# Load order in the projection phase; copying turned probabilities out of PSUM, and the SiLU steps, in the attention phase

A Trainium2 kernel in raw Bass, reviewed for correctness before it was run.

## The reference

~~~python
import jax, jax.numpy as jnp
from jax import lax
import numpy as np
D_MODEL = 1024
BATCH = 1
SEQ = 1024
DEPTH = 1
DEC_BATCH = 1
DEC_SEQ = 64
PAST_LEN = 128
CHUNK = 64
D_MIX = D_MODEL
D_ATTN = D_MIX // 2
D_CONV = D_MIX - D_ATTN
HEAD_DIM = 64
N_HEADS = D_ATTN // HEAD_DIM
CONV_WIDTH = 31
CONV_STATE = CONV_WIDTH - 1
Q_BLOCK = 128
PEER_HEADS = 8
PEER_NKEYS = 128
PEER_EXPERTS = PEER_NKEYS * PEER_NKEYS
PEER_QDIM = 256
PEER_HALF = PEER_QDIM // 2
PEER_TOPK = 16
PEER_TOK_BLOCK = 128
D_IN_PROJ = 3 * D_ATTN + N_HEADS + 2 * D_CONV
RMS_EPS = 1e-6
LN_EPS = 1e-5
kernel_name = 'hymba_conformer_fox_peer_stream_step'
def rms_norm(x, g):
    xf = x.astype(jnp.float32)
    y = xf * lax.rsqrt(jnp.mean(xf * xf, axis=-1, keepdims=True) + RMS_EPS)
    return (y * g.astype(jnp.float32)).astype(x.dtype)
def layer_norm(x, g, b):
    xf = x.astype(jnp.float32)
    mu = jnp.mean(xf, axis=-1, keepdims=True)
    xc = xf - mu
    var = jnp.mean(xc * xc, axis=-1, keepdims=True)
    y = xc * lax.rsqrt(var + LN_EPS) * g.astype(jnp.float32) + b.astype(jnp.float32)
    return y.astype(x.dtype)
def fox_attention(q, k, v, logf, k_past, v_past, logf_past):
    B, T, H, Dh = q.shape
    P = k_past.shape[1]
    L = P + T
    k_all = jnp.concatenate([k_past, k], axis=1).astype(jnp.float32)
    v_all = jnp.concatenate([v_past, v], axis=1).astype(jnp.float32)
    c_all = jnp.cumsum(jnp.concatenate([logf_past, logf], axis=1).astype(jnp.float32), axis=1)
    c_k = jnp.transpose(c_all, (0, 2, 1))
    key_pos = jnp.arange(L)
    qb = Q_BLOCK if T % Q_BLOCK == 0 else T
    nb = T // qb
    scale = HEAD_DIM ** -0.5
    q_blocks = jnp.transpose((q.astype(jnp.float32) * scale).reshape(B, nb, qb, H, Dh), (1, 0, 2, 3, 4))
    cq_blocks = jnp.transpose(c_all[:, P:].reshape(B, nb, qb, H), (1, 0, 3, 2))
    qpos_blocks = (P + jnp.arange(T)).reshape(nb, qb)
    def one_block(args):
        q_blk, cq, qpos = args
        s = jnp.einsum('bqhd,bkhd->bhqk', q_blk, k_all)
        s = s + cq[..., :, None] - c_k[:, :, None, :]
        s = jnp.where(key_pos[None, None, None, :] <= qpos[None, None, :, None], s, -jnp.inf)
        p = jax.nn.softmax(s, axis=-1)
        return jnp.einsum('bhqk,bkhd->bqhd', p, v_all)
    o = lax.map(one_block, (q_blocks, cq_blocks, qpos_blocks))
    return jnp.transpose(o, (1, 0, 2, 3, 4)).reshape(B, T, H * Dh).astype(q.dtype)
def conv_module(a, gate, conv_past, w_dw, b_dw, ln_g, ln_b):
    u = a * jax.nn.sigmoid(gate)
    u_full = jnp.concatenate([conv_past.astype(u.dtype), u], axis=1)
    y = lax.conv_general_dilated(u_full, w_dw[:, None, :].astype(u.dtype), window_strides=(1,),
                                 padding='VALID', dimension_numbers=('NWC', 'WIO', 'NWC'),
                                 feature_group_count=u.shape[-1])
    y = layer_norm(y + b_dw, ln_g, ln_b)
    return jax.nn.silu(y), u_full[:, -CONV_STATE:]
def peer_ffn(x, w_pq, sub_keys, u_emb, v_emb):
    B, T, D = x.shape
    n = B * T
    pad = (-n) % PEER_TOK_BLOCK
    xt = jnp.pad(x.reshape(n, D), ((0, pad), (0, 0)))
    nb = xt.shape[0] // PEER_TOK_BLOCK
    keys = sub_keys.astype(jnp.float32)
    def block(xb):
        t = xb.shape[0]
        q = (xb @ w_pq).astype(jnp.float32).reshape(t, PEER_HEADS, 2, PEER_HALF)
        s = jnp.einsum('thpd,phkd->thpk', q, keys)
        top_s, top_i = lax.top_k(s, PEER_TOPK)
        cand_s = (top_s[:, :, 0, :, None] + top_s[:, :, 1, None, :]).reshape(t, PEER_HEADS, PEER_TOPK * PEER_TOPK)
        cand_i = (top_i[:, :, 0, :, None] * PEER_NKEYS + top_i[:, :, 1, None, :]).reshape(t, PEER_HEADS, PEER_TOPK * PEER_TOPK)
        best_s, best_j = lax.top_k(cand_s, PEER_TOPK)
        expert = jnp.take_along_axis(cand_i, best_j, axis=-1)
        g = jax.nn.softmax(best_s, axis=-1)
        h = jnp.einsum('td,thkd->thk', xb, u_emb[expert])
        act = (g * jax.nn.gelu(h.astype(jnp.float32), approximate=False)).astype(xb.dtype)
        return jnp.einsum('thk,thkd->td', act, v_emb[expert])
    out = lax.map(block, xt.reshape(nb, PEER_TOK_BLOCK, D))
    return out.reshape(nb * PEER_TOK_BLOCK, D)[:n].reshape(B, T, D)
def hybrid_layer(x, k_past, v_past, logf_past, conv_past, g_mix, w_in, b_f, w_dw, b_dw, ln_g, ln_b,
                 w_out, g_ffn, w_pq, sub_keys, u_emb, v_emb):
    B, T, _ = x.shape
    h = rms_norm(x, g_mix)
    z = h @ w_in
    o1 = D_ATTN; o2 = 2 * D_ATTN; o3 = 3 * D_ATTN; o4 = o3 + N_HEADS; o5 = o4 + D_CONV
    q, k, v, f_logit, a, gate = jnp.split(z, [o1, o2, o3, o4, o5], axis=-1)
    q = q.reshape(B, T, N_HEADS, HEAD_DIM)
    k = k.reshape(B, T, N_HEADS, HEAD_DIM)
    v = v.reshape(B, T, N_HEADS, HEAD_DIM)
    logf = jax.nn.log_sigmoid((f_logit + b_f).astype(jnp.float32))
    attn = fox_attention(q, k, v, logf, k_past, v_past, logf_past)
    conv, conv_state = conv_module(a, gate, conv_past, w_dw, b_dw, ln_g, ln_b)
    x = x + jnp.concatenate([attn, conv], axis=-1) @ w_out
    x = x + peer_ffn(rms_norm(x, g_ffn), w_pq, sub_keys, u_emb, v_emb)
    return x, k, v, logf.astype(x.dtype), conv_state
def setup_inputs(seed: int = 0) -> dict:
    key = jax.random.key(seed)
    ks = jax.random.split(key, 24)
    f32 = jnp.float32
    nrm = lambda i, shape, s: jax.random.normal(ks[i], shape, f32) * s
    return {
        'x_prompt': nrm(0, (BATCH, SEQ, D_MODEL), 1.0),
        'x_sample': nrm(1, (DEC_BATCH, DEC_SEQ, D_MODEL), 1.0),
        'cache_k': nrm(2, (DEPTH, DEC_BATCH, PAST_LEN, N_HEADS, HEAD_DIM), 1.0),
        'cache_v': nrm(3, (DEPTH, DEC_BATCH, PAST_LEN, N_HEADS, HEAD_DIM), 1.0),
        'cache_logf': jax.nn.log_sigmoid(3.0 + nrm(4, (DEPTH, DEC_BATCH, PAST_LEN, N_HEADS), 0.5)),
        'state_conv': nrm(5, (DEPTH, DEC_BATCH, CONV_STATE, D_CONV), 0.5),
        'g_mix': 1.0 + nrm(6, (DEPTH, D_MODEL), 0.01),
        'w_in': nrm(7, (DEPTH, D_MODEL, D_IN_PROJ), D_MODEL ** -0.5),
        'b_f': 3.0 + nrm(8, (DEPTH, N_HEADS), 0.5),
        'w_dw': nrm(9, (DEPTH, CONV_WIDTH, D_CONV), CONV_WIDTH ** -0.5),
        'b_dw': nrm(10, (DEPTH, D_CONV), 0.01),
        'ln_g': 1.0 + nrm(11, (DEPTH, D_CONV), 0.01),
        'ln_b': nrm(12, (DEPTH, D_CONV), 0.01),
        'w_out': nrm(13, (DEPTH, D_MIX, D_MODEL), D_MIX ** -0.5),
        'g_ffn': 1.0 + nrm(14, (DEPTH, D_MODEL), 0.01),
        'w_pq': nrm(15, (DEPTH, D_MODEL, PEER_HEADS * PEER_QDIM), D_MODEL ** -0.5),
        'sub_keys': nrm(16, (DEPTH, 2, PEER_HEADS, PEER_NKEYS, PEER_HALF), PEER_HALF ** -0.5),
        'u_emb': nrm(17, (DEPTH, PEER_EXPERTS, D_MODEL), D_MODEL ** -0.5),
        'v_emb': nrm(18, (DEPTH, PEER_EXPERTS, D_MODEL), PEER_HEADS ** -0.5),
        'g_final': 1.0 + nrm(19, (D_MODEL,), 0.01),
    }
def reference(x_prompt, x_sample, cache_k, cache_v, cache_logf, state_conv, g_mix, w_in, b_f, w_dw, b_dw,
              ln_g, ln_b, w_out, g_ffn, w_pq, sub_keys, u_emb, v_emb, g_final):
    xp, xs = x_prompt, x_sample
    bp = xp.shape[0]
    kp_l, vp_l, fp_l, cp_l, ks_l, vs_l, fs_l, cs_l = [], [], [], [], [], [], [], []
    for l in range(DEPTH):
        w = (g_mix[l], w_in[l], b_f[l], w_dw[l], b_dw[l], ln_g[l], ln_b[l], w_out[l], g_ffn[l],
             w_pq[l], sub_keys[l], u_emb[l], v_emb[l])
        empty_kv = jnp.zeros((bp, 0, N_HEADS, HEAD_DIM), xp.dtype)
        empty_f = jnp.zeros((bp, 0, N_HEADS), jnp.float32)
        zero_conv = jnp.zeros((bp, CONV_STATE, D_CONV), xp.dtype)
        xp, kp, vp, fp, cp = hybrid_layer(xp, empty_kv, empty_kv, empty_f, zero_conv, *w)
        xs, ks_, vs_, fs_, cs_ = hybrid_layer(xs, cache_k[l], cache_v[l], cache_logf[l], state_conv[l], *w)
        kp_l.append(kp); vp_l.append(vp); fp_l.append(fp); cp_l.append(cp)
        ks_l.append(ks_); vs_l.append(vs_); fs_l.append(fs_); cs_l.append(cs_)
    y_prompt = rms_norm(xp, g_final)
    y_sample = rms_norm(xs, g_final)
    return (y_prompt, y_sample,
            jnp.stack(kp_l), jnp.stack(vp_l), jnp.stack(fp_l), jnp.stack(cp_l),
            jnp.stack(ks_l), jnp.stack(vs_l), jnp.stack(fs_l), jnp.stack(cs_l))
_drawn_inputs = setup_inputs
def setup_inputs(seed=0):
    import zlib
    import numpy as np
    out = dict(_drawn_inputs(seed))
    spreads = {}
    factors = {'cache_logf': 178.624,
     'g_mix': 4.077,
     'b_dw': 11.899,
     'ln_g': 25.58,
     'ln_b': 26.133,
     'g_ffn': 17.059,
     'g_final': 181.68,
     'cache_k': 3.908,
     'cache_v': 3.18}
    for name, (base, spread) in spreads.items():
        noise = np.random.default_rng([zlib.crc32(name.encode()), seed]).standard_normal(out[name].shape)
        drawn = base * np.exp(spread * noise) if base else spread * noise
        out[name] = __import__('jax').numpy.asarray(drawn.astype(out[name].dtype))
    for name, factor in factors.items():
        out[name] = (out[name] * factor).astype(out[name].dtype)
    return out
~~~

## The kernel before

This version passed the check below.

Parts that the change does not touch are left out, as marked.

~~~python
from contextlib import ExitStack
import numpy as np
import concourse.bass as bass
from concourse import mybir
F32 = mybir.dt.float32
U32 = mybir.dt.uint32
ALU = mybir.AluOpType
ACT = mybir.ActivationFunctionType
AX = mybir.AxisListType
P = 128
BANK = 512
MASKED = -1e30
RMS_EPS = 1e-6
LN_EPS = 1e-5
LEAST = -87.0
class Named:
    pass
class Chain:
    def __init__(self, eng, sem, base=0, held=None):
        self.eng, self.sem, self.base, self.n, self.held = eng, sem, base, 0, held
    def wait(self, sem, value):
        self.eng.wait_ge(sem, value)
        if self.held is not None:
            self.eng.sem_inc(self.held, 1)
    def link(self, ins):
        ins.then_inc(self.sem, 1)
        self.n += 1
# ... lines 28 to 57 left out
def build(nc, x_prompt, x_sample, cache_k, cache_v, cache_logf, state_conv, g_mix, w_in, b_f, w_dw, b_dw,
# ... lines 59 to 68 left out
    d.x1 = nc.dram_tensor("x1_rows", (P, s.D), F32, kind="Internal").ap()
    d.xn2 = nc.dram_tensor("xn2_rows", (P, s.D), F32, kind="Internal").ap()
    d.catT = nc.dram_tensor("cat_turned", (s.NB + 1, P, s.DCH, P), F32, kind="Internal").ap()
    with ExitStack() as ctx:
        g = Named()
        g.ident = ctx.enter_context(nc.sbuf_tensor("ident", [P, P], F32))
        g.neg_half = ctx.enter_context(nc.sbuf_tensor("neg_half", [P, 1], F32))
        g.w_out = ctx.enter_context(nc.sbuf_tensor("w_out_sb", [P, s.DCH, s.D], F32))
        g.ps = ctx.enter_context(nc.psum_tensor("ps", [P, 8, BANK], F32))
        g.cat_stored = [ctx.enter_context(nc.semaphore(f"cat_stored{i}")) for i in range(2)]
# ... lines 79 to 83 left out
def caches(nc, s, ctx):
    c = Named()
    def sb(name, shape):
        return ctx.enter_context(nc.sbuf_tensor(name, shape, F32))
# ... lines 88 to 95 left out
    c.k_stored, c.v_stored, c.misc_stored = (ctx.enter_context(nc.semaphore(n)) for n in ("k_stored", "v_stored", "misc_stored"))
# ... lines 97 to 99 left out
def phase_a(nc, s, d, g, c):
    with ExitStack() as ctx:
        def sb(name, shape):
            return ctx.enter_context(nc.sbuf_tensor(name, shape, F32))
        def sem(name):
            return ctx.enter_context(nc.semaphore(name))
        COLS = {}
# ... lines 107 to 110 left out
        ORDER = ("gate", "a", "f", "k", "q", "v")
        NPROJ = len(ORDER)
        HALO = s.TAPS - 1
        NVEC = s.DCH + 3 * s.CCH
        low, low_at = g.w_out[:, :, :].rearrange("p c n -> p (c n)"), [0]
        def below(width, rows=P):
            low_at[0] += width
            assert low_at[0] <= s.DCH * s.D
# ... lines 119 to 128 left out
        V_HIGH = s.DCH - 2
# ... lines 130 to 185 left out
        BLOCKS = s.NB + 1
        HB, GATE, A_, F_, Q_, K_, V_ = 0, 2, 3, 4, 5, 6, 7
        PARTS = [(slice(x * s.TS, (x + 1) * s.TS), slice(x * (BANK // 2), (x + 1) * (BANK // 2))) for x in range(2)]
        assert s.DA == s.DC == BANK
        BANK_OF = {"gate": GATE, "a": A_, "f": F_, "q": Q_, "k": K_, "v": V_}
        KTB, UTB = 2, 0
        PAST = 1
        block = ctx.enter_context(nc.Block())
        @block.sync
        def _(sp):
            sp.dma_start(x[:, :], d.x_prompt[0, 0:P, :]).then_inc(x_here, 16)
            sp.dma_start(vecs[0:s.DCH, :], d.g_mix[0].rearrange("(c p) -> c p", p=P)).then_inc(small_here, 16)
            for i, v in enumerate((d.b_dw, d.ln_g, d.ln_b)):
                lo = s.DCH + i * s.CCH
                sp.dma_start(vecs[lo:lo + s.CCH, :], v[0].rearrange("(c p) -> c p", p=P)).then_inc(small_here, 16)
            w_rows = d.w_in[0].rearrange("(c p) n -> p c n", p=P)
            def load_weights(name):
                lo, width = COLS[name]
                if name == "v":
                    sp.dma_start(w_v[:, :, :], w_rows[:, 0:V_HIGH, lo:lo + width]).then_inc(w_here[name], 16)
                    sp.dma_start(w_v_low, w_rows[:, V_HIGH:s.DCH, lo:lo + width]).then_inc(w_here[name], 16)
                else:
                    to = lo - s.DA if lo > COLS["v"][0] else lo
                    sp.dma_start(w_in[:, :, to:to + width], w_rows[:, :, lo:lo + width]).then_inc(w_here[name], 16)
            load_weights(ORDER[0])
            sp.dma_start(taps[:, :], d.w_dw[0]).then_inc(small_here, 16)
            sp.dma_start(state[:, :], d.state_conv[0, 0]).then_inc(small_here, 16)
            sp.dma_start(bf[:, :], d.b_f[0].partition_broadcast(P)).then_inc(small_here, 16)
            sp.dma_start(k_aug[:, :, 0:s.HD], d.cache_k[0, 0]).then_inc(past_here, 16)
            sp.dma_start(logf_past[:, :], d.cache_logf[0, 0]).then_inc(past_here, 16)
            sp.dma_start(c.values[:, s.NB, :], d.cache_v[0, 0].rearrange("t h e -> t (h e)")).then_inc(past_here, 16)
            for name in ORDER[1:]:
                load_weights(name)
            def stores(b, kb, k_out, v_out, rows):
                sp.wait_ge(k_ready, b + 2)
                sp.dma_start(k_out, k_aug[0:rows, :, 0:s.HD]).then_inc(k_stored, 16)
                sp.wait_ge(v_ready, b + 2)
                sp.dma_start(v_out, c.values[0:rows, kb, :]).then_inc(v_stored, 16)
            def prompt_stores(b):
                if isinstance(b, int):
                    v = c.values[:, b, :]
                else:
                    v = c.values[:, bass.ds(b, 1), :].rearrange("p a n -> p (a n)")
                sp.wait_ge(k_ready, b + 2)
# ... lines 230 to 244 left out
            stores(s.NB, s.SAMPLE_KB, d.k_sample[0, 0], d.v_sample[0, 0].rearrange("t h e -> t (h e)"), s.TS)
            sp.wait_ge(u_ready, 1 + BLOCKS)
            for rows, cols in PARTS:
                sp.dma_start(d.conv_sample[0, 0][:, cols], u[rows.stop - HALO:rows.stop, cols]).then_inc(misc_stored, 16)
            sp.wait_ge(logf_ready, 1 + 2 * BLOCKS)
            sp.dma_start(d.logf_prompt[0, 0].rearrange("(b p) h -> p b h", p=P), logfs[:, 0:s.NB, :]).then_inc(misc_stored, 16)
            sp.dma_start(d.logf_sample[0, 0], logfs[0:s.TS, s.NB, :]).then_inc(misc_stored, 16)
        @block.gpsimd
        def _(pool):
# ... lines 254 to 264 left out
            SETUP_LINKS = chain.n
            pool.wait_ge(consts, 3)
            LINKS = 3
# ... lines 268 to 285 left out
            pool.wait_ge(rstd_ready, 1)
            nc.gpsimd.tensor_scalar(k_aug[:, :, s.HD], cum_past[:, :], -1.0, None, ALU.mult).then_inc(kaug_ready, 1)
            pool.wait_ge(kaug_ready, 1)
            with pool.Fori(0, s.NB) as b:
# ... lines 290 to 297 left out
        def _(act):
# ... lines 299 to 372 left out
            SETUP_LINKS, LINKS = chain.n, 2
# ... lines 374 to 449 left out
        def _(dve):
# ... lines 451 to 457 left out
            def gated(b, rows, dst, sample=False):
# ... lines 459 to 466 left out
                dve.wait_ge(proj_psum, NPROJ * b + 3)
                nc.vector.tensor_tensor(out=z[:, :], in0=ps[:, F_, 0:s.H], in1=bf[:, :], op=ALU.add).then_inc(z_ready, 1)
                dve.wait_ge(uT_psum, b + 1)
                if sample:
# ... lines 471 to 476 left out
                ins.then_inc(uT_ready, 1)
            def convolved(b, y_of, at=None, then=None):
                dve.wait_ge(uT_ready, b + 2)
                for j in range(s.TAPS):
# ... lines 481 to 496 left out
            SETUP_LINKS, LINKS = chain.n, s.TAPS * s.CCH + 1
# ... lines 498 to 510 left out
def phase_b(nc, s, d, g, c):
    with ExitStack() as ctx:
        def sb(name, shape):
            return ctx.enter_context(nc.sbuf_tensor(name, shape, F32))
        def sem(name):
            return ctx.enter_context(nc.semaphore(name))
        HALF = BANK // P
        assert s.CCH == 4 and s.DA == BANK and s.H == 8
        w_out = g.w_out
        mask = sb("mask", [P, P])
        qT = sb("qT_b", [s.HD + 1, 2, s.H, P])
        scores = sb("scores", [P, 4 * BANK])
        probs = sb("probs", [P, 4 * BANK])
        probsT = sb("probsT", [P, 4, 2 * BANK])
        top = sb("row_max", [P, s.H])
        ntop = sb("neg_row_max", [P, s.H])
# ... lines 527 to 532 left out
        z = sb("z_b", [P, s.DC])
        gate = sb("silu_gate", [P, s.CCH, P])
        yn = sb("yn_b", [P, s.CCH, P])
        catT = sb("catT", [P, 2, s.DCH, P])
        x1 = sb("x1_b", [P, s.D])
        xn = sb("xn_b", [P, s.D])
        gf = sb("g_ffn_rows", [P, s.D])
        rms = sb("rms_b", [P, 3])
        tapped = sb("tapped", [P, s.CCH, s.TS])
        w_here, x_here, gf_here = sem("w_here_b"), sem("x_here_b"), sem("gf_here")
        ones_ready, zeros_ready, mask_ready = sem("ones_ready"), sem("zeros_ready"), sem("mask_ready")
        qT_psum, qT_ready = sem("qT_psum"), sem("qT_ready")
        s_psum, top_ready, p_ready, pn_ready = sem("s_psum"), sem("top_ready"), sem("p_ready"), sem("pn_ready")
        pT_psum, pTa_ready, pTd_ready, pv_psum = sem("pT_psum"), sem("pTa_ready"), sem("pTd_ready"), sem("pv_psum")
        y_psum, mv_ready, lnr_ready, z_ready = sem("y_psum"), sem("mv_ready"), sem("lnr_ready"), sem("z_ready_b")
        zT_psum, yn_ready, held_ready, gate_ready, conv_ready = (
            sem("zT_psum"), sem("yn_ready"), sem("held_ready"), sem("gate_ready"), sem("conv_ready"))
        oT_ready, cat_stored = sem("oT_ready"), g.cat_stored
        x1_psum, x1_ready, ss_ready, rms_ready, xn_ready = (
            sem("x1_psum"), sem("x1_ready"), sem("ss_ready"), sem("rms_ready_b"), sem("xn_ready_b"))
        x1_stored, xn_stored = sem("x1_stored"), sem("xn_stored")
        dve_chain, pool_chain = sem("dve_chain_b"), sem("pool_chain_b")
        taps_done = sem("taps_done")
        TAPS_A_BLOCK = s.TAPS // (s.NB - 1) + 1
        ps = g.ps
        S_, PT_, O_, T_ = 0, 4, 6, 7
        H = s.H
        BLOCKS = s.NB + 1
        HEADS = H * BLOCKS
        flat_scores = ps[:, S_:S_ + 4, :].rearrange("p a n -> p (a n)")
        flat_turned = ps[:, PT_:PT_ + 2, :].rearrange("p a n -> p (a n)")
        def keys_of(n):
            b = n // H
            return (b + 1, 0) if b < s.NB else (2, s.NB)
        def wide(n):
            return keys_of(n)[0] > HALF
        def units(n):
            return {n % 4} if not wide(n) else {2 * (n % 2), 2 * (n % 2) + 1}
        def turned_units(n):
            return {n % 2} if not wide(n) else {0, 1}
        def at(n):
            return min(units(n)) * BANK
        def turned_at(n):
            return min(turned_units(n)) * BANK
        def weighed_before(n):
            return max(n - n % 2 - 2, 0)
        def heads_before(n, places):
            return max([m + 1 for m in range(n) if places(m) & places(n)], default=0)
        def wide_before(n):
            return sum(wide(m) for m in range(n))
        def ahead(n):
            far = n + 3
            near = n < 0 or not wide(n)
            return min(far if near and not wide(min(far, HEADS - 1)) else n + 2, HEADS - 1)
        def conv_at(b, head):
            return head if b < s.NB else head - 2
        block = ctx.enter_context(nc.Block())
        @block.sync
        def _(sp):
            sp.dma_start(x1[:, :], d.x_prompt[0, 0:P, :]).then_inc(x_here, 16)
            sp.dma_start(gf[:, :], d.g_ffn[0].partition_broadcast(P)).then_inc(gf_here, 16)
            sp.wait_ge(c.k_stored, 16 * (1 + BLOCKS))
            sp.wait_ge(c.v_stored, 16 * BLOCKS)
            sp.wait_ge(c.misc_stored, 80)
            sp.dma_start(w_out[:, :, :], d.w_out[0].rearrange("(c p) n -> p c n", p=P)).then_inc(w_here, 16)
            for b in range(BLOCKS):
                sp.wait_ge(conv_ready, b + 1)
                sp.wait_ge(oT_ready, b + 1)
                sp.dma_start(d.catT[b], catT[:, b % 2, :, :]).then_inc(cat_stored[b % 2], 16)
                if b == 3:
                    sp.wait_ge(x1_ready, 2)
# ... lines 604 to 609 left out
        def _(pool):
            chain = Chain(pool, pool_chain)
            def tap(j):
                y = c.convT[:, :, s.NB * P:s.NB * P + s.TS]
                chain.link(nc.gpsimd.tensor_tensor(out=tapped[:, :, :], in0=c.uT[:, :, j:j + s.TS],
                                                   in1=c.tapsT[:, :, j:j + 1].broadcast_to([P, s.CCH, s.TS]), op=ALU.mult))
                before = c.b_dw.unsqueeze(2).broadcast_to([P, s.CCH, s.TS]) if j == 0 else y
                ins = nc.gpsimd.tensor_tensor(out=y, in0=tapped[:, :, :], in1=before, op=ALU.add)
                if j + 1 < s.TAPS:
                    chain.link(ins)
# ... lines 620 to 624 left out
            for b in range(BLOCKS):
# ... lines 626 to 628 left out
                if b == 3:
                    pool.wait_ge(ss_ready, 1)
                    chain.link(nc.gpsimd.tensor_scalar(rms[:, 1:2], rms[:, 0:1], 1.0 / s.D, RMS_EPS, ALU.mult, ALU.add))
                    nc.gpsimd.tensor_tensor(out=rms[:, 2:3], in0=rms[:, 1:2], in1=g.neg_half[:, :], op=ALU.pow).then_inc(rms_ready, 1)
                if b < s.NB:
                    for j in range(b * TAPS_A_BLOCK, min((b + 1) * TAPS_A_BLOCK, s.TAPS)):
                        tap(j)
        @block.tensor
        def _(pe):
# ... lines 638 to 642 left out
            def scores_of(n):
                b, h = n // H, n % H
                nkb, kb0 = keys_of(n)
                if h == 0:
                    pe.wait_ge(qT_ready, 2 * (b + 1))
                if heads_before(n, units):
                    pe.wait_ge(top_ready, heads_before(n, units))
                for lo in range(0, nkb * P, BANK):
                    hi = min(lo + BANK, nkb * P)
                    pe.matmul(flat_scores[:, at(n) + lo:at(n) + hi], qT[:, b % 2, h, :],
                              c.keysT[:, h, kb0 * P + lo:kb0 * P + hi], start=True, stop=hi != nkb * P)
                lo = at(n) + (nkb - 1) * P
                if n == 0:
                    pe.wait_ge(mask_ready, 1)
                pe.matmul(flat_scores[:, lo:lo + P], g.ident[:, :], mask[:, :], start=False, stop=True).then_inc(s_psum, 1)
            def turn_probs(n):
                pe.wait_ge(pn_ready, n + 1)
                before = heads_before(n, turned_units)
                if before:
                    pe.wait_ge(pTa_ready, before)
                if wide_before(before):
                    pe.wait_ge(pTd_ready, wide_before(before))
                for i in range(keys_of(n)[0]):
                    ins = pe.transpose(flat_turned[:, turned_at(n) + i * P:turned_at(n) + (i + 1) * P],
                                       probs[:, at(n) + i * P:at(n) + (i + 1) * P], g.ident[:, :])
                ins.then_inc(pT_psum, 1)
            def weigh_values(n):
                nkb, kb0 = keys_of(n)
                pe.wait_ge(pTa_ready, n + 2)
                if wide(n):
                    pe.wait_ge(pTd_ready, wide_before(n + 2))
                for i in range(nkb):
                    for m in (n, n + 1):
                        h, low = m % H, (m % 2) * s.HD
                        ins = pe.matmul(ps[low:low + s.HD, O_, (h // 2) * P:(h // 2 + 1) * P],
                                        c.values[:, kb0 + i, h * s.HD:(h + 1) * s.HD],
                                        probsT[:, m % 4, i * P:(i + 1) * P],
                                        start=(i == 0), stop=(i == nkb - 1))
                        if i == nkb - 1:
                            ins.then_inc(pv_psum, 1)
            def project(half):
                if half == 0:
                    pe.wait_ge(w_here, 16)
                    pe.wait_ge(oT_ready, 1)
                    pe.wait_ge(conv_ready, 1)
                for i in range(s.DCH):
                    ins = pe.matmul(ps[:, T_, :], catT[:, 0, i, :], w_out[:, i, half * BANK:(half + 1) * BANK],
                                    start=(i == 0), stop=(i == s.DCH - 1))
                ins.then_inc(x1_psum, 1)
            for i in range(2):
                if i:
# ... lines 694 to 698 left out
            for n in range(HEADS):
                b, h = n // H, n % H
                turn_probs(n)
                for m in range(ahead(n - 1) + 1, ahead(n) + 1):
                    scores_of(m)
                if h < 2 and b + 1 < BLOCKS:
                    if h == 0:
                        if b > 0:
# ... lines 707 to 712 left out
                if h == conv_at(b, 2):
                    pe.wait_ge(qT_ready, 2 * min(b + 2, BLOCKS))
                    if b + 1 == BLOCKS:
                        pe.wait_ge(yn_ready, b)
                        pe.wait_ge(taps_done, 1)
# ... lines 718 to 734 left out
        def _(act):
            def queries_out(b, i):
                act.wait_ge(qT_psum, 2 * b + i + 1)
                if b >= 2 and i == 0:
                    act.wait_ge(s_psum, H * (b - 1))
                nc.scalar.copy(qT[0:s.HD, b % 2, 4 * i:4 * i + 4, :],
                               ps[0:s.HD, T_, :].rearrange("p (h t) -> p h t", t=P)).then_inc(qT_ready, 1)
            def exp(n):
                width, h = keys_of(n)[0] * P, n % H
                act.wait_ge(top_ready, n + 1)
                if heads_before(n, units):
                    act.wait_ge(pT_psum, heads_before(n, units))
                nc.scalar.activation(probs[:, at(n):at(n) + width], scores[:, at(n):at(n) + width], ACT.Exp,
                                     bias=ntop[:, h:h + 1], accum_out=rs[:, h:h + 1]).then_inc(p_ready, 1)
            def probs_out(n):
                width = min(keys_of(n)[0], HALF) * P
                act.wait_ge(pT_psum, n + 1)
                if weighed_before(n):
                    act.wait_ge(pv_psum, weighed_before(n))
                nc.scalar.copy(probsT[:, n % 4, 0:width],
                               flat_turned[:, turned_at(n):turned_at(n) + width]).then_inc(pTa_ready, 1)
            def outputs_out(b):
                act.wait_ge(pv_psum, H * (b + 1))
                if b >= 2:
                    act.wait_ge(cat_stored[b % 2], 16 * (b // 2))
                if b == 2:
                    act.wait_ge(x1_psum, 2)
                nc.scalar.copy(catT[:, b % 2, 0:s.CCH, :], ps[:, O_, :].rearrange("p (c t) -> p c t", t=P)).then_inc(oT_ready, 1)
            def conv_scaled(b):
                act.wait_ge(zT_psum, b + 1)
                if b > 0:
                    act.wait_ge(conv_ready, b)
                for i in range(s.CCH):
                    ins = nc.scalar.activation(yn[:, i, :], ps[:, T_, i * P:(i + 1) * P], ACT.Identity,
                                               bias=c.ln_b[:, i:i + 1], scale=c.ln_g[:, i:i + 1])
                ins.then_inc(yn_ready, 1)
            def silu_exp(b):
                act.wait_ge(held_ready, b + 1)
                nc.scalar.activation(gate[:, :, :], gate[:, :, :], ACT.Exp, scale=-1.0).then_inc(gate_ready, 1)
            for i in range(2):
                queries_out(0, i)
            for n in range(ahead(-1)):
                exp(n)
            for n in range(HEADS):
# ... lines 779 to 783 left out
                if h == 1 and b > 0:
                    outputs_out(b - 1)
                probs_out(n)
                if h < 2 and b + 1 < BLOCKS:
                    queries_out(b + 1, h)
                if h == conv_at(b, 6):
# ... lines 790 to 792 left out
                if h == 6 and b == s.NB:
                    silu_exp(b)
            outputs_out(BLOCKS - 1)
        @block.vector
        def _(dve):
            chain = Chain(dve, dve_chain)
            def row_max(n):
                b, h = n // H, n % H
                width = keys_of(n)[0] * P
                dve.wait_ge(s_psum, n + 1)
                if heads_before(n, units):
                    dve.wait_ge(p_ready, heads_before(n, units))
                chain.link(nc.vector.tensor_scalar(scores[:, at(n):at(n) + width], flat_scores[:, at(n):at(n) + width],
                                                   c.cum[:, b, h:h + 1], None, ALU.add, ALU.max, accum_out=top[:, h:h + 1]))
                nc.vector.tensor_scalar(ntop[:, h:h + 1], top[:, h:h + 1], -1.0, None, ALU.mult).then_inc(top_ready, 1)
            def norm_probs(n):
                width, h = keys_of(n)[0] * P, n % H
                dve.wait_ge(p_ready, n + 1)
                chain.link(nc.vector.reciprocal(rinv[:, h:h + 1], rs[:, h:h + 1]))
                nc.vector.tensor_scalar(probs[:, at(n):at(n) + width], probs[:, at(n):at(n) + width], rinv[:, h:h + 1], None,
                                        ALU.mult).then_inc(pn_ready, 1)
            def probs_out(n):
                width = keys_of(n)[0] * P
                dve.wait_ge(pT_psum, n + 1)
                if weighed_before(n):
                    dve.wait_ge(pv_psum, weighed_before(n))
                nc.vector.tensor_copy(probsT[:, n % 4, BANK:width], flat_turned[:, BANK:width]).then_inc(pTd_ready, 1)
            def residual(half):
                cols = slice(half * BANK, (half + 1) * BANK)
                dve.wait_ge(x1_psum, half + 1)
                if half == 0:
                    dve.wait_ge(x_here, 16)
                nc.vector.tensor_tensor(out=x1[:, cols], in0=ps[:, T_, :], in1=x1[:, cols], op=ALU.add).then_inc(x1_ready, 1)
            def hold(b):
                dve.wait_ge(yn_ready, b + 1)
                nc.vector.tensor_scalar(gate[:, :, :], yn[:, :, :], LEAST, None, ALU.max).then_inc(held_ready, 1)
            def inverse_gate(b):
                dve.wait_ge(gate_ready, b + 1)
                chain.link(nc.vector.tensor_scalar(gate[:, :, :], gate[:, :, :], 1.0, None, ALU.add))
                chain.link(nc.vector.reciprocal(gate[:, :, :], gate[:, :, :]))
            def silu(b):
                if b >= 2:
                    dve.wait_ge(cat_stored[b % 2], 16 * (b // 2))
                if b == 2:
                    dve.wait_ge(x1_psum, 2)
                nc.vector.tensor_tensor(out=catT[:, b % 2, s.CCH:s.DCH, :], in0=yn[:, :, :], in1=gate[:, :, :],
                                        op=ALU.mult).then_inc(conv_ready, 1)
            nc.vector.memset(mask[:, :], 0.0).then_inc(zeros_ready, 1)
            nc.vector.memset(qT[s.HD:s.HD + 1, :, :, :], 1.0).then_inc(ones_ready, 1)
            for n in range(ahead(-1) + 1):
                row_max(n)
            norm_probs(0)
            for n in range(HEADS):
                b, h = n // H, n % H
                if h == 2 and b == 3:
                    dve.wait_ge(x1_ready, 2)
                    nc.vector.tensor_tensor_reduce(out=xn[:, :], in0=x1[:, :], in1=x1[:, :], scale=1.0, scalar=0.0, op0=ALU.mult,
                                                   op1=ALU.add, accum_out=rms[:, 0:1]).then_inc(ss_ready, 1)
                if h == 7 and b == 3:
                    dve.wait_ge(rms_ready, 1)
                    dve.wait_ge(gf_here, 16)
                    nc.vector.scalar_tensor_tensor(out=xn[:, :], in0=x1[:, :], scalar=rms[:, 2:3], in1=gf[:, :],
                                                   op0=ALU.mult, op1=ALU.mult).then_inc(xn_ready, 1)
                if wide(n):
                    probs_out(n)
                if n + 1 < HEADS:
                    norm_probs(n + 1)
                for m in range(ahead(n - 1) + 1, ahead(n) + 1):
                    row_max(m)
                if h == 0 and b in (2, 3):
                    residual(b - 2)
                if h == conv_at(b, 3):
                    dve.wait_ge(y_psum, b + 1)
                    chain.link(nc.vector.bn_stats(stats[:, :], ps[:, T_, :]))
                    nc.vector.bn_aggr(mv[:, :], stats[:, :]).then_inc(mv_ready, 1)
                if h == conv_at(b, 4):
                    dve.wait_ge(mv_ready, b + 1)
                    dve.wait_ge(lnr_ready, b + 1)
                    if b > 0:
                        dve.wait_ge(zT_psum, b)
                    nc.vector.tensor_scalar(z[:, :], ps[:, T_, :], mv[:, 0:1], lnr[:, 0:1], ALU.subtract, ALU.mult).then_inc(z_ready, 1)
                if h == 2 and b > 0:
                    inverse_gate(b - 1)
                if h == 3 and b > 0:
                    silu(b - 1)
                if h == conv_at(b, 7):
                    hold(b)
            inverse_gate(BLOCKS - 1)
            silu(BLOCKS - 1)
def phase_c(nc, s, d, g):
    with ExitStack() as ctx:
        def sb(name, shape, dt=F32):
            return ctx.enter_context(nc.sbuf_tensor(name, shape, dt))
        def sem(name):
            return ctx.enter_context(nc.semaphore(name))
        K, PH = s.K, s.PH
        RING = 8
        DIAGS = 8
        GROUP = 2
        NGROUPS = K // GROUP
        PAIR = 2 * s.HALF
        NEG = -3.0e38
        PROMPT = s.NB * PH
        HEADS = PROMPT + PH // 2
        LAST = PROMPT + PH
# ... lines 898 to 904 left out
        w_out = g.w_out
        catT = sb("catT_c", [P, s.DCH, P])
        x1 = sb("x1_c", [P, 2, s.D])
        xn = sb("xn_c", [P, 2, s.D])
        xnT = sb("xnT_c", [P, s.DCH, P])
        rows = sb("uv_rows", [P, RING, 2 * s.D])
        keys = rows[:, RING - 1, :].rearrange("p (x e) -> p x e", e=s.HALF)
        q = sb("q_c", [P, PAIR])
        qT = sb("qT_c", [P, 2, P])
# ... lines 914 to 963 left out
        Q_, S_, XT_ = 4, 5, 6
        BLOCKS = s.NB + 1
# ... lines 966 to 976 left out
        FIRST_ROUTED = 4
        HALVES = (slice(0, s.TS), slice(s.TS, P))
# ... lines 979 to 984 left out
        block = ctx.enter_context(nc.Block())
        def cat_stored(eng):
            for i in range(2):
                eng.wait_ge(g.cat_stored[i], 16 * ((BLOCKS + 1 - i) // 2))
        @block.sync
        def _(sp):
            def load_cat(p):
                sp.dma_start(catT[:, :, :], d.catT[p]).then_inc(cat_here, 16)
            def load_residual(p):
                src = (d.x_prompt[0, p * P:(p + 1) * P, :] if p < s.NB else
# ... lines 995 to 1015 left out
            for b in range(BLOCKS):
                if b + 2 < BLOCKS:
                    sp.wait_ge(x1_psum, b + 1)
                    load_cat(b + 2)
                store(b)
                if b + 2 < BLOCKS:
                    sp.wait_ge(y_stored, 16 * (b + 1))
                    load_residual(b + 2)
            sp.wait_ge(y_stored, 16 * BLOCKS)
        @block.gpsimd
        def _(pool):
            nc.gpsimd.tensor_tensor(out=ident_twice[:, :], in0=g.ident[:, 0:s.TS], in1=g.ident[:, s.TS:P],
                                    op=ALU.add).then_inc(consts, 1)
            nc.gpsimd.iota(count[:, :], pattern=[[1, K]], base=0, channel_multiplier=0,
                           allow_small_or_imprecise_dtypes=True).then_inc(consts, 1)
# ... lines 1031 to 1049 left out
            for n in range(HEADS):
# ... lines 1051 to 1054 left out
                for k in range(K):
# ... lines 1056 to 1058 left out
                    if made_in(n, 0) == s.NB and k == K - 1:
                        pool.wait_ge(cat_here, 16 * s.NB)
                        nc.gpsimd.tensor_copy(catT[:, :, HALVES[1]], catT[:, :, HALVES[0]]).then_inc(cat_twice, 1)
                    if made_in(n, 3) and k == 3:
                        inverse_rms1(made_in(n, 3))
            inverse_rms(s.NB)
        @block.tensor
        def _(pe):
# ... lines 1067 to 1116 left out
            def project(p, i):
# ... lines 1118 to 1125 left out
                if i == 2 * s.DCH - 1:
                    ins.then_inc(x1_psum, 1)
            def gains(p):
                if p == 1:
# ... lines 1130 to 1284 left out
        def _(dve):
            chain = Chain(dve, choose_chain)
            sums = Chain(dve, sum_chain)
            def choose(r):
# ... lines 1289 to 1328 left out
                chain.arrived()
                nc.vector.tensor_scalar(nbest_, best_[:, 0:1], -1.0, None, ALU.mult).then_inc(best_ready, 1)
                chain.sent(nc.vector.max_index(best_j[:, 8:K], best_[:, 8:K], flat_left))
                yield
# ... lines 1333 to 1351 left out
                nc.vector.scalar_tensor_tensor(out=experts[:, h, :], in0=key_f[:, 0, :], scalar=float(s.NKEYS), in1=key_f[:, 1, :],
                                               op0=ALU.mult, op1=ALU.add).then_inc(experts_ready, 1)
            def dot(n, k):
                m = K * n + k
# ... lines 1356 to 1359 left out
                nc.vector.tensor_tensor_reduce(out=row, in0=row, in1=xn[:, block_of(n) % 2, :], scale=1.0, scalar=0.0, op0=ALU.mult,
                                               op1=ALU.add, accum_out=dots[:, n % 2, k:k + 1]).then_inc(dot_done, 1)
            def inverse_gate(n):
                if n < PROMPT:
                    dve.wait_ge(exps_ready, n + 1)
                else:
                    dve.wait_ge(gate_chain, PROMPT + 3 * (n - PROMPT) + 2)
                nc.vector.reciprocal(gate_inv[:, n % 2:n % 2 + 1], expsum[:, slot_of(n):slot_of(n) + 1]).then_inc(gate_chain, 1)
            def weights(n, i):
                ks = slice(i * GROUP, (i + 1) * GROUP)
# ... lines 1370 to 1374 left out
                nc.vector.scalar_tensor_tensor(out=act_w[:, n % 2, ks], in0=gelu[:, n % 2, ks], scalar=gate_inv[:, n % 2:n % 2 + 1],
                                               in1=exps[:, slot_of(n), ks], op0=ALU.mult, op1=ALU.mult).then_inc(act_ready, 1)
            UPPER = slice(s.TS, P)
            def pair_experts(v):
# ... lines 1379 to 1405 left out
            def mean_square(b):
                r = P if b < s.NB else s.TS
                nc.vector.tensor_tensor_reduce(out=xn[0:r, b % 2, :], in0=x1[0:r, b % 2, :], in1=x1[0:r, b % 2, :], scale=1.0,
                                               scalar=0.0, op0=ALU.mult, op1=ALU.add, accum_out=rms[0:r, 0:1]).then_inc(final_chain, 1)
            def mean_scaled(b):
                r = P if b < s.NB else s.TS
                dve.wait_ge(final_chain, b + 1)
                nc.vector.tensor_scalar(rms[0:r, 1:2], rms[0:r, 0:1], 1.0 / s.D, RMS_EPS, ALU.mult, ALU.add).then_inc(ms_ready, 1)
            def normalise(b):
                r = P if b < s.NB else s.TS
# ... lines 1416 to 1418 left out
                nc.vector.scalar_tensor_tensor(out=x1[0:r, b % 2, :], in0=x1[0:r, b % 2, :], scalar=rms[0:r, 2:3], in1=gf[0:r, :],
                                               op0=ALU.mult, op1=ALU.mult).then_inc(y_ready, 1)
            def projected(p):
                dve.wait_ge(x1_here, 16 * (p + 1))
                dve.wait_ge(x1_psum, p)
                nc.vector.tensor_tensor(out=x1[:, p % 2, :], in0=x1[:, p % 2, :],
                                        in1=ps[:, XT_:XT_ + 2, :].rearrange("p a n -> p (a n)"), op=ALU.add).then_inc(x1_ready, 1)
            def mean_square1(p):
                dve.wait_ge(x1_ready, 2 * p - 1)
                nc.vector.tensor_tensor_reduce(out=xn[:, p % 2, :], in0=x1[:, p % 2, :], in1=x1[:, p % 2, :], scale=1.0,
                                               scalar=0.0, op0=ALU.mult, op1=ALU.add, accum_out=rms1[:, 0:1]).then_inc(x1_ready, 1)
            def mean_scaled1(p):
                dve.wait_ge(x1_ready, 2 * p)
                nc.vector.tensor_scalar(rms1[:, 1:2], rms1[:, 0:1], 1.0 / s.D, RMS_EPS, ALU.mult, ALU.add).then_inc(ms1_ready, 1)
            def normalise1(p):
                dve.wait_ge(rstd1_ready, p)
                dve.wait_ge(gains_psum, p)
                nc.vector.scalar_tensor_tensor(out=xn[:, p % 2, :], in0=x1[:, p % 2, :], scalar=rms1[:, 2:3],
                                               in1=ps[:, XT_:XT_ + 2, :].rearrange("p a n -> p (a n)"),
                                               op0=ALU.mult, op1=ALU.mult).then_inc(xn_ready, 1)
            dve.wait_ge(consts, 2)
            for r in range(2):
# ... lines 1441 to 1494 left out
INPUTS = ["x_prompt", "x_sample", "cache_k", "cache_v", "cache_logf", "state_conv", "g_mix", "w_in", "b_f", "w_dw",
          "b_dw", "ln_g", "ln_b", "w_out", "g_ffn", "w_pq", "sub_keys", "uv_emb", "g_final"]
def kernel(**inputs):
# ... lines 1498 to 1503 left out
    for name in INPUTS:
        a = np.ascontiguousarray(laid[name])
        arrays["in_" + name] = a
        args.append(nc.dram_tensor("in_" + name, a.shape, mybir.dt.from_np(a.dtype), kind="ExternalInput").ap())
# ... lines 1508 to 1513 left out
    for i, shape in enumerate(outs):
        args.append(nc.dram_tensor(f"out_{i}", shape, F32, kind="ExternalOutput").ap())
# ... lines 1516 to 1519 left out
~~~

## The change

The change shifts work off VectorE in the attention phase and evens out what remains. ScalarE now copies the whole transposed probability tile of a head from PSUM to `probsT`, also for heads with more than four key blocks, so the second copier and its semaphore `pTd_ready` go away. The SiLU of the conv branch is cut into four channel chunks spread over heads 2 to 5 of the next block, or over heads 2 and 3 in the sample block. In the projection phase the small vectors and caches are loaded ahead of all the projection weights.

~~~diff
--- before.py
+++ after.py
@@ -206,16 +206,15 @@
                     sp.dma_start(w_v_low, w_rows[:, V_HIGH:s.DCH, lo:lo + width]).then_inc(w_here[name], 16)
                 else:
                     to = lo - s.DA if lo > COLS["v"][0] else lo
                     sp.dma_start(w_in[:, :, to:to + width], w_rows[:, :, lo:lo + width]).then_inc(w_here[name], 16)
-            load_weights(ORDER[0])
             sp.dma_start(taps[:, :], d.w_dw[0]).then_inc(small_here, 16)
             sp.dma_start(state[:, :], d.state_conv[0, 0]).then_inc(small_here, 16)
             sp.dma_start(bf[:, :], d.b_f[0].partition_broadcast(P)).then_inc(small_here, 16)
             sp.dma_start(k_aug[:, :, 0:s.HD], d.cache_k[0, 0]).then_inc(past_here, 16)
             sp.dma_start(logf_past[:, :], d.cache_logf[0, 0]).then_inc(past_here, 16)
             sp.dma_start(c.values[:, s.NB, :], d.cache_v[0, 0].rearrange("t h e -> t (h e)")).then_inc(past_here, 16)
-            for name in ORDER[1:]:
+            for name in ORDER:
                 load_weights(name)
             def stores(b, kb, k_out, v_out, rows):
                 sp.wait_ge(k_ready, b + 2)
                 sp.dma_start(k_out, k_aug[0:rows, :, 0:s.HD]).then_inc(k_stored, 16)
@@ -542,9 +541,9 @@
         w_here, x_here, gf_here = sem("w_here_b"), sem("x_here_b"), sem("gf_here")
         ones_ready, zeros_ready, mask_ready = sem("ones_ready"), sem("zeros_ready"), sem("mask_ready")
         qT_psum, qT_ready = sem("qT_psum"), sem("qT_ready")
         s_psum, top_ready, p_ready, pn_ready = sem("s_psum"), sem("top_ready"), sem("p_ready"), sem("pn_ready")
-        pT_psum, pTa_ready, pTd_ready, pv_psum = sem("pT_psum"), sem("pTa_ready"), sem("pTd_ready"), sem("pv_psum")
+        pT_psum, pTa_ready, pv_psum = sem("pT_psum"), sem("pTa_ready"), sem("pv_psum")
         y_psum, mv_ready, lnr_ready, z_ready = sem("y_psum"), sem("mv_ready"), sem("lnr_ready"), sem("z_ready_b")
         zT_psum, yn_ready, held_ready, gate_ready, conv_ready = (
             sem("zT_psum"), sem("yn_ready"), sem("held_ready"), sem("gate_ready"), sem("conv_ready"))
         oT_ready, cat_stored = sem("oT_ready"), g.cat_stored
@@ -577,10 +576,8 @@
         def weighed_before(n):
             return max(n - n % 2 - 2, 0)
         def heads_before(n, places):
             return max([m + 1 for m in range(n) if places(m) & places(n)], default=0)
-        def wide_before(n):
-            return sum(wide(m) for m in range(n))
         def ahead(n):
             far = n + 3
             near = n < 0 or not wide(n)
             return min(far if near and not wide(min(far, HEADS - 1)) else n + 2, HEADS - 1)
@@ -659,19 +656,15 @@
                 pe.wait_ge(pn_ready, n + 1)
                 before = heads_before(n, turned_units)
                 if before:
                     pe.wait_ge(pTa_ready, before)
-                if wide_before(before):
-                    pe.wait_ge(pTd_ready, wide_before(before))
                 for i in range(keys_of(n)[0]):
                     ins = pe.transpose(flat_turned[:, turned_at(n) + i * P:turned_at(n) + (i + 1) * P],
                                        probs[:, at(n) + i * P:at(n) + (i + 1) * P], g.ident[:, :])
                 ins.then_inc(pT_psum, 1)
             def weigh_values(n):
                 nkb, kb0 = keys_of(n)
                 pe.wait_ge(pTa_ready, n + 2)
-                if wide(n):
-                    pe.wait_ge(pTd_ready, wide_before(n + 2))
                 for i in range(nkb):
                     for m in (n, n + 1):
                         h, low = m % H, (m % 2) * s.HD
                         ins = pe.matmul(ps[low:low + s.HD, O_, (h // 2) * P:(h // 2 + 1) * P],
@@ -746,9 +739,9 @@
                     act.wait_ge(pT_psum, heads_before(n, units))
                 nc.scalar.activation(probs[:, at(n):at(n) + width], scores[:, at(n):at(n) + width], ACT.Exp,
                                      bias=ntop[:, h:h + 1], accum_out=rs[:, h:h + 1]).then_inc(p_ready, 1)
             def probs_out(n):
-                width = min(keys_of(n)[0], HALF) * P
+                width = keys_of(n)[0] * P
                 act.wait_ge(pT_psum, n + 1)
                 if weighed_before(n):
                     act.wait_ge(pv_psum, weighed_before(n))
                 nc.scalar.copy(probsT[:, n % 4, 0:width],
@@ -810,14 +803,8 @@
                 dve.wait_ge(p_ready, n + 1)
                 chain.link(nc.vector.reciprocal(rinv[:, h:h + 1], rs[:, h:h + 1]))
                 nc.vector.tensor_scalar(probs[:, at(n):at(n) + width], probs[:, at(n):at(n) + width], rinv[:, h:h + 1], None,
                                         ALU.mult).then_inc(pn_ready, 1)
-            def probs_out(n):
-                width = keys_of(n)[0] * P
-                dve.wait_ge(pT_psum, n + 1)
-                if weighed_before(n):
-                    dve.wait_ge(pv_psum, weighed_before(n))
-                nc.vector.tensor_copy(probsT[:, n % 4, BANK:width], flat_turned[:, BANK:width]).then_inc(pTd_ready, 1)
             def residual(half):
                 cols = slice(half * BANK, (half + 1) * BANK)
                 dve.wait_ge(x1_psum, half + 1)
                 if half == 0:
@@ -825,19 +812,25 @@
                 nc.vector.tensor_tensor(out=x1[:, cols], in0=ps[:, T_, :], in1=x1[:, cols], op=ALU.add).then_inc(x1_ready, 1)
             def hold(b):
                 dve.wait_ge(yn_ready, b + 1)
                 nc.vector.tensor_scalar(gate[:, :, :], yn[:, :, :], LEAST, None, ALU.max).then_inc(held_ready, 1)
-            def inverse_gate(b):
-                dve.wait_ge(gate_ready, b + 1)
-                chain.link(nc.vector.tensor_scalar(gate[:, :, :], gate[:, :, :], 1.0, None, ALU.add))
-                chain.link(nc.vector.reciprocal(gate[:, :, :], gate[:, :, :]))
-            def silu(b):
-                if b >= 2:
-                    dve.wait_ge(cat_stored[b % 2], 16 * (b // 2))
-                if b == 2:
-                    dve.wait_ge(x1_psum, 2)
-                nc.vector.tensor_tensor(out=catT[:, b % 2, s.CCH:s.DCH, :], in0=yn[:, :, :], in1=gate[:, :, :],
-                                        op=ALU.mult).then_inc(conv_ready, 1)
+            def silu(b, i):
+                if i == 0:
+                    dve.wait_ge(gate_ready, b + 1)
+                chain.link(nc.vector.tensor_scalar(gate[:, i, :], gate[:, i, :], 1.0, None, ALU.add))
+                chain.link(nc.vector.reciprocal(gate[:, i, :], gate[:, i, :]))
+                if i == 0:
+                    if b >= 2:
+                        dve.wait_ge(cat_stored[b % 2], 16 * (b // 2))
+                    if b == 2:
+                        dve.wait_ge(x1_psum, 2)
+                ins = nc.vector.tensor_tensor(out=catT[:, b % 2, s.CCH + i, :], in0=yn[:, i, :], in1=gate[:, i, :], op=ALU.mult)
+                if i == s.CCH - 1:
+                    ins.then_inc(conv_ready, 1)
+            def silu_at(b, h):
+                if b == s.NB:
+                    return {2: (0, 1), 3: (2, 3)}.get(h, ())
+                return (h - 2,) if 2 <= h < 2 + s.CCH else ()
             nc.vector.memset(mask[:, :], 0.0).then_inc(zeros_ready, 1)
             nc.vector.memset(qT[s.HD:s.HD + 1, :, :, :], 1.0).then_inc(ones_ready, 1)
             for n in range(ahead(-1) + 1):
                 row_max(n)
@@ -852,10 +845,8 @@
                     dve.wait_ge(rms_ready, 1)
                     dve.wait_ge(gf_here, 16)
                     nc.vector.scalar_tensor_tensor(out=xn[:, :], in0=x1[:, :], scalar=rms[:, 2:3], in1=gf[:, :],
                                                    op0=ALU.mult, op1=ALU.mult).then_inc(xn_ready, 1)
-                if wide(n):
-                    probs_out(n)
                 if n + 1 < HEADS:
                     norm_probs(n + 1)
                 for m in range(ahead(n - 1) + 1, ahead(n) + 1):
                     row_max(m)
@@ -870,16 +861,15 @@
                     dve.wait_ge(lnr_ready, b + 1)
                     if b > 0:
                         dve.wait_ge(zT_psum, b)
                     nc.vector.tensor_scalar(z[:, :], ps[:, T_, :], mv[:, 0:1], lnr[:, 0:1], ALU.subtract, ALU.mult).then_inc(z_ready, 1)
-                if h == 2 and b > 0:
-                    inverse_gate(b - 1)
-                if h == 3 and b > 0:
-                    silu(b - 1)
+                if b > 0:
+                    for i in silu_at(b, h):
+                        silu(b - 1, i)
                 if h == conv_at(b, 7):
                     hold(b)
-            inverse_gate(BLOCKS - 1)
-            silu(BLOCKS - 1)
+            for i in range(s.CCH):
+                silu(BLOCKS - 1, i)
 def phase_c(nc, s, d, g):
     with ExitStack() as ctx:
         def sb(name, shape, dt=F32):
             return ctx.enter_context(nc.sbuf_tensor(name, shape, dt))
~~~

## The check

The check is the build for the chip, then a run in the instruction-level simulator with its race detector on. The run must end, and the outputs must be finite and agree with the reference within bounds. The ways it can end:

A. it passes
B. a data race: two accesses to the same memory (SBUF, PSUM or DRAM) that nothing orders, a PSUM bank conflict among them
C. a semaphore race: a wait that different increments can meet, or an increment or clear that is not ordered with a wait and can change what the wait sees
D. deadlock or hang: instructions wait on each other for ever, whether the build finds the cycle, the simulator stops, or the run times out
E. NaN or inf turns up in an output or on the way
F. wrong values: finite, but they differ from the reference by more than the check allows
G. a read of memory that was never written or still holds another tile's data, or an access out of bounds
H. the build refuses the kernel: no space, an operand or instruction that the hardware rules do not allow, or a check of the builder such as low-precision accumulation
I. the chip stops the program with an error

## The review, before the run

**Turned probabilities, banks 4 and 5.** PE writes them in `turn_probs`, and ScalarE is now the only reader.
- A wide head has `turned_units` {0, 1}, so `heads_before` gives n, and `pe.wait_ge(pTa_ready, before)` waits for the full copy of head n-1.
- Head 32, the first wide one, waits for 32.
- On the way back, head 64 (bank 0) and head 65 (bank 1) both wait for 64, which is head 63's two-bank copy.
- `pTa_ready` now signals all `width` columns, so dropping `pTd_ready` loses no edge on these banks.

**`probsT`.** It has four slots of 1024 columns, and the widest head is 8*128 = 1024. Slot n%4 last held head n-4. `weighed_before(n)` gives 2 for heads 4 and 5, and 4 for heads 6 and 7, which covers that head. `weigh_values(n)` waits for `pTa_ready` n+2, which covers both heads it reads.

**Two-bank ScalarE read.** The PSUM page allows ScalarE to read any dtype, and the Trainium skill's "Advanced Engine Details and Errata" says one instruction may read several banks. The source is contiguous fp32 and the copy is exact.

**Lost VectorE wait on `pT_psum`.** No remaining VectorE access leaned on it:
- `row_max` waits for `s_psum` and `p_ready`.
- `norm_probs` waits for `p_ready`, and `exp` itself waits for `pT_psum` before it overwrites `probs`.
- `ntop` is reused eight heads later, while the `p_ready` wait already covers at least head n-4.

**SiLU chunks.** `silu(b, 0)` waits for `gate_ready`, which one activation over all of `gate` increments. Chunks 1 to 3 follow in VectorE order. Each in-place step is closed by `chain.link`, so the multiply reads a finished reciprocal. The slices are all [128, 128], and `CCH + i` runs from 4 to 7.

**`conv_ready`.** It rises once per block, on chunk 3, so it still reaches 9. The first three multiplies carry no increment, but VectorE is in order. `conv_scaled` on ScalarE already signals four instructions through the last one.

**Reuse of `gate` and `yn`.** In prompt block b the chunks end at head 5. `conv_scaled(b)` appears to sit at head 6 behind `act.wait_ge(conv_ready, b)`, and `hold(b)` is at head 7. In block 8 the chunks end at head 3, `conv_scaled` appears to sit at head 4 and `hold` is at head 5. `silu_at` has the sample exception this needs. The last block's chunks run after the loop.

**Deadlock.** The tightest new edge is ScalarE at head 6 waiting for VectorE's head 5.
- For a wide n = 8b+5, VectorE first needs `exp(n+1)`, which by the look-ahead belongs to ScalarE's iteration n.
- It also needs `scores_of(n+2)` from PE's iteration n, whose own wait is `top_ready` n+1, behind `turn_probs(n)`, which waits for `pn_ready` n+1 and `pTa_ready` n.
- Neither needs ScalarE's iteration n+1, so the wait is met.

**`catT` reuse.** The `cat_stored` and `x1_psum` waits move from head 3 to head 2. For b = 2, `x1_psum` 2 was already awaited by `residual(1)` at head 0 of block 3. For b = 8, `cat_stored[0]` must reach 64, and the stores of blocks 0, 2, 4 and 6 supply it. `project(0)` needs `conv_ready` 1, now reached at n = 13. Its consumer `residual(0)` runs at n = 16, which suggests `project(0)` is issued around there.

**Chain count.** 72 + 72 + 9 + 72 = 225 links on `dve_chain`, each waited for by VectorE itself.

**Load order.** No wait stands between the moved loads. Destinations and semaphores are unchanged, and the order of the DMAs within `small_here` and within `past_here` is unchanged.

**Least trust.** The later `conv_ready` deserves it most, because the PE place of `project` and the ScalarE place of `conv_scaled` are in omitted lines. A leftover use of `pTd_ready` or `wide_before` there would stop the build.

Chances: A 91%, B 3%, C 1%, D 2%, E 0.5%, F 1%, G 0.5%, H 1%, I 0%.

Forecast: A

## The result

The version passed the check. It also gave the right result on a Trainium2 chip.

## Which parts matter

Each of these was run through the same check:

- the change without its part at lines 217 to 546 (from `for name in ORDER[1:]:`) of the kernel before: deadlocked ("DeadlockException: Deadlock detected! / simulate(): machine quiescent with 5 timeline(s) still parked — deadlock: /   core 0 I-165: parked on SemWait { wait: SyncWait { sync_type: semaphore, id: 128, ant_name: Some("ez_ready"), wait_mode: sem_ge_reg, wait_value: None, wait_reg: Some("Pool_tmp_162") }, receive_overhead_ns: 8 }")

## Why

The version passed the check and gave the right result on the chip. Only one run with a part left out is shown, and it concerns the load order. The rest is a reading of the code.

**Weight loads, settled in part by a run.** The change deletes the early `load_weights(ORDER[0])` and turns `for name in ORDER[1:]:` into `for name in ORDER:`. Together they load all six names once.
- The run without the part at lines 217 to 546 kept the deletion but also kept `ORDER[1:]`. The `gate` columns were then never requested. `pTd_ready` stayed declared with no user.
- That run deadlocked. The one parked wait printed is a wait on `ez_ready` with its value held in the register `Pool_tmp_162`.
- In code order: SP issues the loads, PE projects, VectorE passes `dve.wait_ge(proj_psum, NPROJ * b + 3)` and signals `z_ready`, and the `ez_ready` waiter comes later. With `gate` first in `ORDER`, PE probably waits for `w_here["gate"]`, which no DMA increments, and everything later waits behind it. PE's wait and the producer of `ez_ready` are in omitted lines, so these links are inferred. On this reading it is a missing increment, not a cycle.

**Banks 4 and 5.** In the printed lines of the phase PE writes them and ScalarE alone reads them now. `pe.wait_ge(pTa_ready, before)` covers both banks, because the copy's width is now `keys_of(n)[0] * P`.
- For wide heads 32 to 63, `before` is n.
- Heads 64 and 65 both wait for 64, the full copy of head 63.
- Had the `min(..., HALF)` stayed in ScalarE's copy, columns from `BANK` up of `probsT` would be unwritten for wide heads while `weigh_values` reads them (not run).

**`probsT`.** Slot `n % 4` last held head n-4. `act.wait_ge(pv_psum, weighed_before(n))` asks for 2 at heads 4 and 5, and 4 at heads 6 and 7, so the old head has been consumed. `weigh_values` waits for `pTa_ready` n+2, which covers both heads of its pair.

**SiLU chunks.** `gate_ready` is awaited at chunk 0 and covers the whole `gate` tile. `conv_ready` is incremented once per block, on chunk 3, so it keeps its old count. The store of `catT` waits for it through `sp.wait_ge(conv_ready, b + 1)`, and `conv_scaled` waits for it before it rewrites `yn`. Chunks 0 to 2 are covered because VectorE runs in order. An increment on chunk 0 instead would let both proceed while later chunks still read `yn` and write `catT` (not run).

**Later `conv_ready`.** It now comes at head 5 of a prompt block instead of head 3. `conv_scaled` appears to sit at head 6, and `hold` is at head 7. In block 8 these move to heads 4 and 5, and `silu_at` finishes its chunks by head 3. That the run ended shows the later signal closes no cycle.

**What is not settled.** No run isolates the ScalarE copy, the removal of `pTd_ready`, the chunked SiLU or the exception in `silu_at`. Whether block 8 needs the exception for correctness or only for speed is not shown. The printed deadlock names one of five parked timelines.

## On a chip

The version was also run on a Trainium2 chip and gave the right result, so the result itself is not left open there. That run does not show how much margin the ordering has: by the skill page on PSUM, two engines collide on one bank and quadrant when their accesses overlap in time, so the safety of banks 4 and 5 rests on the `pT_psum` and `pTa_ready` waits in the code.

## The review in hindsight

The forecast was right. A main step was the count for banks 4 and 5: `heads_before` gives n for a wide head and 64 for heads 64 and 65, and ScalarE's copy now has the full width, so `pTa_ready` alone carries what two semaphores carried. The placing of `conv_ready` on chunk 3, against the reuse of `yn` and `gate`, was another step that mattered.

One check was thin. Under "Load order" the review says that destinations and semaphores are unchanged and that no wait stands between the moved loads. It does not count that each name in `ORDER` is still loaded exactly once. The run with the loop left at `ORDER[1:]` shows that this count decides between a pass and a deadlock. The two changed lines, `load_weights(ORDER[0])` removed and `for name in ORDER:`, show it directly.

## What to carry to other kernels

When a loop takes over a call that stood before it, count that every item is still issued exactly once. Here the deletion without the widened loop left one load out, and the run deadlocked; the printed wait was on `ez_ready`, not on a semaphore of the weight loads. When two engines shared the emptying of a PSUM tile and one takes it all, check that the remaining semaphore now fires after the full width and that every reuse of the tile and every reader of the copy waits for it, since a write that comes too early replaces columns not yet copied.
